# A change to a kernel

A Trainium2 kernel in Tile for eight cores. Each change is traced through the code before it is run; then its result is given, and at the end why.

## The inputs

From the reference program:

~~~python
D_MODEL = 1024
BATCH = 1
SEQ = 256
DEPTH = 2
CTX_LEN = 256
GRID_W = 64
N_Q_HEADS = 8
N_KV_HEADS = 2
HEAD_DIM = 64
ATTN_WIDTH = N_Q_HEADS * HEAD_DIM
KV_WIDTH = N_KV_HEADS * HEAD_DIM
Q_BLOCK = 128
ROPE_THETA = 10000.0
LRU_WIDTH = 512
LRU_BLOCKS = 8
LRU_BLOCK = LRU_WIDTH // LRU_BLOCKS
CONV_WIDTH = 4
LRU_C = 8.0
N_DIRS = 2
MIX_WIDTH = ATTN_WIDTH + LRU_WIDTH
IN_WIDTH = ATTN_WIDTH + 2 * KV_WIDTH + 2 * LRU_WIDTH
N_EXPERTS = 16
N_EXPERT_GROUPS = 4
EXPERTS_PER_GROUP = N_EXPERTS // N_EXPERT_GROUPS
TOP_K = 2
D_EXPERT = 512
N_MOD = 6
NORM_EPS = 1e-6
kernel_name = "hybrid_gqa_rglru_grouped_moe_dit"
_drawn_inputs = setup_float32
def setup_float32(seed: int = 0) -> dict:
    key = jax.random.key(0)
    ks = jax.random.split(key, 32)
    f32 = jnp.float32
    D = D_MODEL
    def nrm(k, shape, scale):
        return jax.random.normal(k, shape, f32) * scale
    a_pow = jax.random.uniform(ks[16], (DEPTH, N_DIRS, LRU_WIDTH), f32, minval=0.9, maxval=0.999)
    a_base = a_pow ** (1.0 / LRU_C)
    lru_lambda = jnp.log(a_base) - jnp.log1p(-a_base)
    return {
        "x": nrm(ks[0], (BATCH, SEQ, D), 1.0),
        "c": nrm(ks[1], (BATCH, D), 1.0),
        "ctx": nrm(ks[2], (BATCH, CTX_LEN, D), 1.0),
        "c_ctx": nrm(ks[3], (D,), 1.0),
        "ada_w": nrm(ks[4], (DEPTH, D, N_MOD * D), 0.5 * D ** -0.5),
        "ada_b": nrm(ks[5], (DEPTH, N_MOD * D), 0.02),
        "norm1_g": 1.0 + nrm(ks[6], (DEPTH, D), 0.02),
        "w_in": nrm(ks[7], (DEPTH, D, IN_WIDTH), D ** -0.5),
        "q_norm_g": 1.0 + nrm(ks[8], (DEPTH, HEAD_DIM), 0.02),
        "k_norm_g": 1.0 + nrm(ks[9], (DEPTH, HEAD_DIM), 0.02),
        "conv_w": nrm(ks[10], (DEPTH, CONV_WIDTH, LRU_WIDTH), CONV_WIDTH ** -0.5),
        "conv_b": nrm(ks[11], (DEPTH, LRU_WIDTH), 0.02),
        "lru_wa": nrm(ks[12], (DEPTH, N_DIRS, LRU_BLOCKS, LRU_BLOCK, LRU_BLOCK), LRU_BLOCK ** -0.5),
        "lru_ba": nrm(ks[13], (DEPTH, N_DIRS, LRU_WIDTH), 0.1),
        "lru_wx": nrm(ks[14], (DEPTH, N_DIRS, LRU_BLOCKS, LRU_BLOCK, LRU_BLOCK), LRU_BLOCK ** -0.5),
        "lru_bx": nrm(ks[15], (DEPTH, N_DIRS, LRU_WIDTH), 0.1),
        "lru_lambda": lru_lambda,
        "attn_out_g": 1.0 + nrm(ks[17], (DEPTH, ATTN_WIDTH), 0.02),
        "lru_out_g": 1.0 + nrm(ks[18], (DEPTH, LRU_WIDTH), 0.02),
        "w_out": nrm(ks[19], (DEPTH, MIX_WIDTH, D), MIX_WIDTH ** -0.5),
        "norm2_g": 1.0 + nrm(ks[20], (DEPTH, D), 0.02),
        "router_w": nrm(ks[21], (D, N_EXPERTS), D ** -0.5),
        "router_b": nrm(ks[22], (N_EXPERTS,), 0.01),
        "exp_w_gate": nrm(ks[23], (DEPTH, N_EXPERTS, D, D_EXPERT), D ** -0.5),
        "exp_w_up": nrm(ks[24], (DEPTH, N_EXPERTS, D, D_EXPERT), D ** -0.5),
        "exp_w_down": nrm(ks[25], (DEPTH, N_EXPERTS, D_EXPERT, D), D_EXPERT ** -0.5),
        "final_g": 1.0 + nrm(ks[26], (D,), 0.02),
    }
def setup_float32(seed=0):
    import zlib
    import numpy as np
    out = dict(_drawn_inputs(seed))
    spreads = {}
    factors = {'q_norm_g': 4.987,
     'k_norm_g': 3.853,
     'lru_ba': 8.0,
     'attn_out_g': 2.997,
     'lru_out_g': 4.079,
     'final_g': 2.777}
    for name, (base, spread) in spreads.items():
        noise = np.random.default_rng([zlib.crc32(name.encode()), seed]).standard_normal(out[name].shape)
        drawn = base * np.exp(spread * noise) if base else spread * noise
        out[name] = __import__('jax').numpy.asarray(drawn.astype(out[name].dtype))
    for name, factor in factors.items():
        out[name] = (out[name] * factor).astype(out[name].dtype)
    return out
def setup_inputs():
    return {k: jnp.asarray(v).astype(jnp.bfloat16) for k, v in setup_float32(0).items()}
~~~

## The kernel

This version passes the check below. Parts that the changes do not touch are left out, as marked.

~~~python
import numpy as np
from concourse import mybir
import concourse.bass as bass
BF = mybir.dt.bfloat16
F16 = mybir.dt.float16
F32 = mybir.dt.float32
U32 = mybir.dt.uint32
A = mybir.AluOpType
AF = mybir.ActivationFunctionType
X = mybir.AxisListType.X
CORES = [list(range(8))]
ALL = ("core_a", "core_b", "hbm")
EPS = 1e-6
LNEXP = "natural_log_exp_and_others"
# ... lines 15 to 44 left out
def kernel(tc, ins, outs):
    nc = tc.nc
    V, S, G, PE, SP = nc.vector, nc.scalar, nc.gpsimd, nc.tensor, nc.sync
# ... lines 48 to 63 left out
    def after(dma, *marks):
        for m in marks:
            tc.add_manual_dep(dma.ins, m.ins.name, SYNC, reason="pacing of a bulk load")
        return dma
    with (
        tc.sbuf_pool(name="cst", bufs=1) as C,
        tc.sbuf_pool(name="wts", bufs=1) as W,
        tc.sbuf_pool(name="big", bufs=1) as B,
        tc.sbuf_pool(name="tmp", bufs=1) as T,
        tc.psum_pool(name="ps", bufs=8) as PS,
        tc.manual_schedule(engines={mybir.EngineType.PE, mybir.EngineType.DVE, mybir.EngineType.Activation}),
    ):
        def ps(shape=(128, 512), dt=F32):
            return PS.tile(list(shape), dt, name="ps", tag="ps")
        def warm(n, rows=None):
            pw = ps()
            for i in range(n):
                PE.matmul(pw[:], lhsT=idb, rhs=ada0[:, 0:512], start=True, stop=True)
        crow = C.tile([2, 128], BF, name="crow")
        cb16 = C.tile([128, 256], BF, name="cb16")
        idb = cb16[:, 0:128]
        bdt = cb16[:, 128:256]
        ada0 = W.tile([128, 2048], BF, name="ada0")
        xt = T.tile([128, 4, 1024], BF, name="xt", tag="hid")
        p1 = C.tile([128, 128], BF, name="p1")
        p2 = C.tile([42, 128], BF, name="p2")
        V.memset(p2[:], 0.0)
        SP.dma_start(out=crow[0:1, :], in_=ins["c_ctx"][:].rearrange("(o n) -> o n", o=1))
# ... lines 92 to 97 stand in the diff
        SP.dma_start(out=xt[:, 2:4], in_=ins["x"][0].rearrange("(t p) d -> p t d", p=128))
        S.dma_start(out=p1[112:128, :], in_=ins["norm2_g"].rearrange("l (b p) -> (l b) p", p=128))
        def load_win(l, cols=range(5), w=None, marks=()):
            if w is None:
                w = W.tile([128, 8, 5, 64], BF, name=f"win{l}", tag="win", bufs=2)
            src = ins["w_in"][l].rearrange("(k p) c -> p k c", p=128)
            offs = [pid * 64, kv * 64 + 512, kv * 64 + 640, pid * 64 + 768, pid * 64 + 1280]
            for i in cols:
# ... lines 106 to 112 stand in the diff
        SP.dma_start(out=p2[40:42, 0:64], in_=ins["conv_b"][:, :])
        SP.dma_start(out=p2[0:16, 0:64], in_=ins["attn_out_g"].rearrange("l (r p) -> (l r) p", p=64))
        SP.dma_start(out=p2[0:16, 64:128], in_=ins["lru_out_g"].rearrange("l (r p) -> (l r) p", p=64))
        SP.dma_start(out=p2[16:24, :], in_=ins["final_g"].rearrange("(b p) -> b p", p=128))
        rows = C.tile([1, 272], BF, name="rows")
        rows3 = rows[:, 0:256].rearrange("o (l a p) -> o l a p", l=2, a=2)
        SP.dma_start(out=rows3[:, :, 0], in_=ins["q_norm_g"][:, :].unsqueeze(0))
        SP.dma_start(out=rows3[:, :, 1], in_=ins["k_norm_g"][:, :].unsqueeze(0))
        SP.dma_start(out=rows[:, 256:272], in_=ins["router_b"].rearrange("(o n) -> o n", o=1))
        cf32 = C.tile([128, 272], F32, name="cf32")
        SP.dma_start(out=cf32[:], in_=c_f32[:, :])
        rope = cf32[:, 0:256].rearrange("p (a b c) -> p a b c", a=2, b=2)
        iot = cf32[:, 256:272]
        def load_ada(l, *marks):
            n = 4096 if l == 0 else 6144
            w = W.tile([128, 6144], BF, name=f"ada{l}r", tag="adar")
            for o in range(0, n, 2048):
                after(SP.dma_start(out=w[:, o:o + 2048], in_=ins["ada_w"][l, :, 6144 - n + o:6144 - n + o + 2048]), *marks)
            return w
        def load_wout(l, *marks):
            w = W.tile([128, 8, 1024], BF, name="wout", tag="wout")
            for h in range(2):
                after(SP.dma_start(out=w[h * 64:h * 64 + 64],
                                   in_=ins["w_out"][l, h * 512:h * 512 + 512, :].rearrange("(r p) c -> p r c", p=64)), *marks)
            return w
        def load_up(l, e, *marks):
            ws = []
            for nm, key in (("wg", "exp_w_gate"), ("wu", "exp_w_up")):
                w = W.tile([128, 8, 512], BF, name=nm + str(e), tag=nm + str(e))
                after(SP.dma_start(out=w[:], in_=ins[key][l, e].rearrange("(k p) c -> p k c", p=128)), *marks)
                ws.append(w)
            return ws
        def load_down(l, e, *marks):
            w = W.tile([128, 4, 1024], BF, name="wd" + str(e), tag="wd" + str(e))
            after(SP.dma_start(out=w[:], in_=ins["exp_w_down"][l, e].rearrange("(k p) c -> p k c", p=128)), *marks)
            return w
        S.preload_act_table_set("exp_and_others")
        pc = ps((128, 2), BF)
        PE.transpose(pc[:], crow[:], idb[0:2, 0:2])
        cT = C.tile([128, 2], F32, name="cT")
# ... lines 153 to 164 stand in the diff
        eps = epst[:, 0:1]
        def rsqrt(out, in_, n):
# ... lines 167 to 176 stand in the diff
            mark = V.tensor_add(mp[:].rearrange("p (b s) -> p b s", s=2), hi[:], pm[:, :, 2:4])
            return mp, mark
        def mod_gather(name, mp, nblk):
            mr = T.tile([128, 8, nblk * 2], F32, name="mr" + name, tag="mr")
            with tc.collective(replica_groups=CORES, shared_outs=[mr[:]], sems=1) as cc:
                inc = cc.remote_dma_broadcast_einops(mr[:], mp[:], remote_sem=cc.sems[0], repeat="R p f -> S p R f")
                cc.wait_inc(cc.sems[0], inc or 16, acquire=[mr[:]])
            return mr
        def mod_sum(name, mr, nblk, b0):
            ms = T.tile([128, nblk * 2], F32, name="ms" + name, tag="ms")
            V.tensor_reduce(ms[:], mr[:].rearrange("p r f -> p f r"), axis=X, op=A.add)
            dst = mod[:].rearrange("p l m b s -> p (l m b) s")[:, b0:b0 + nblk, :]
            return V.tensor_add(dst, ms[:].rearrange("p (b s) -> p b s", s=2),
                                prm[:, b0:b0 + nblk].unsqueeze(2).to_broadcast([128, nblk, 2]))
        idh = C.tile([128, 128], F16, name="idh")
        G.tensor_copy(idh[:], idb)
        idf = C.tile([128, 128], F32, name="idf")
# ... lines 194 to 201 stand in the diff
        prm = C.tile([128, 128], F32, name="prm")
        V.tensor_copy(prm[:], pt[:])
        ss4 = T.tile([128, 4], F32, name="ss4")
        for t in range(4):
            sqx = T.tile([128, 1024], BF, name="sqx", tag="ti" if t % 2 else "tr")
            if t != 1:
                S.activation(sqx[:], xt[:, t], AF.Square, accum_out=ss4[:, t:t + 1])
            else:
                V.scalar_tensor_tensor(out=sqx[:], in0=xt[:, t], scalar=1.0, in1=xt[:, t], op0=A.mult, op1=A.mult,
                                       accum_out=ss4[:, t:t + 1])
        rs4 = T.tile([128, 4], F32, name="rs4")
        rsqrt(rs4[:], ss4[:], 1024)
        drs = T.tile([128, 4, 128], F16, name="drs", tag="qT")
        for t in range(4):
            V.tensor_scalar(out=drs[:, t], in0=idb, scalar1=rs4[:, t:t + 1], scalar2=None, op0=A.mult)
        mark_e1 = mod_sum("a", mra, 16, 0)
# ... lines 218 to 239 stand in the diff
        def proj_k(l, hB, k, pqs):
            for s in (1, 0):
                for t in range(2):
                    PE.matmul(pqs[s][:, t, 0:192], lhsT=hB[:, k, s, t * 128:t * 128 + 128],
                              rhs=win[l][:, k, 0:3, :].rearrange("p a b -> p (a b)"),
                              start=(k == 0 and t == 0), stop=(k == 7 and t == 1))
        pqs0 = [ps((128, 2, 256)) for s in range(2)]
        hB0 = T.tile([128, 8, 2, 256], F16, name="hB", tag="ys")
        for k in range(8):
            px = ps((128, 4, 128))
            for t in range(4):
                PE.matmul(px[:, t], lhsT=xt[:, t, k * 128:k * 128 + 128], rhs=drs[:, t], start=True, stop=True)
# ... lines 252 to 254 left out
            S.activation(hB0[:, k, 0], pxs[:, 0], AF.Identity, scale=am0[:, k, 0:1], bias=mod[:, 0, 0, k, 0:1])
            V.tensor_scalar(out=hB0[:, k, 1], in0=pxs[:, 1], scalar1=am0[:, k, 1:2],
                            scalar2=mod[:, 0, 0, k, 1:2], op0=A.mult, op1=A.add)
        proj_k(0, hB0, 7, pqs0)
        wax = C.tile([128, 2, 2, 128], BF, name="wax")
        G.memset(wax[:], 0.0)
        for d in range(2):
            for i, nm in enumerate(("lru_wa", "lru_wx")):
                SP.dma_start(out=wax[d * 64:d * 64 + 64, :, i, d * 64:d * 64 + 64],
                             in_=ins[nm][:, d, 0].rearrange("l p c -> p l c"))
        ada_r = [load_ada(0, mark_e1), None]
        xo = C.tile([64, 1024], BF, name="xo")
        SP.dma_start(out=xo[0:32, :], in_=ins["ctx"][0, bass.ds(pid * 32, 32), :])
        SP.dma_start(out=xo[32:64, :], in_=ins["x"][0, bass.ds(pid * 32, 32), :])
        rwb = C.tile([128, 8, 16], BF, name="rwb")
        SP.dma_start(out=rwb[:], in_=ins["router_w"].rearrange("(k p) e -> p k e", p=128))
        selt = C.tile([16, 2, 128], F16, name="selt")
        SP.dma_start(out=selt[:], in_=c_sel[bass.ds(pid, 1), :, :, :].rearrange("o a b c -> (o a) b c"))
        wout = [load_wout(0, mark_e1), None]
        wgu = [[load_up(0, 0, mark_e1), None], [None, None]]
# ... lines 275 to 280 stand in the diff
                o = l * 128 + qk * 64
                g = gq[:, o:o + 64]
                G.tensor_mul(cg[:, :, qk, :], rope[:, 0], g.unsqueeze(1).to_broadcast([128, 2, 64]))
                g4 = g.rearrange("p (a b c) -> p a b c", a=2, b=2)
                s4v = rope[:, 1].rearrange("p t (a b c) -> p t a b c", a=2, b=2)
                o4 = sg[:, :, qk, :].rearrange("p t (a b c) -> p t a b c", a=2, b=2)
                for t in range(2):
                    for b in range(2):
# ... lines 289 to 306 stand in the diff
        def late_setup():
            G.tensor_copy(outg[:], prm2[:, 0:16].rearrange("p (l r) -> p l r", l=2))
            G.tensor_copy(rw[:], rwb[:])
            px = ps((128, 8, 64), BF)
# ... lines 311 to 316 stand in the diff
        V.tensor_copy(gq[:], pb[:])
        rb = gq[0:64, 256:272]
        layer_tables(0)
        def bc_mod(v, s0):
            ns = 2 - s0
            return v[:, :, s0:2].unsqueeze(3).to_broadcast([128, v.shape[1], ns, 32])
        def xview(t, s0):
            return t[:, :, s0 * 32:64].rearrange("p b (s t) -> p b s t", t=32)
        def norm_stats(s0):
            nt = 64 - 32 * s0
            sq = T.tile([128, 8, nt], BF, name="nsq", tag="nsq")
            pn = ps((128, nt))
            for hf in range(2):
                bs = slice(hf * 4, hf * 4 + 4)
                S.activation(sq[:, bs], xT[:, bs, s0 * 32:64], AF.Square)
                for b in range(hf * 4, hf * 4 + 4):
                    PE.matmul(pn[:], lhsT=onesb[:], rhs=sq[:, b, :], start=(b == 0), stop=(b == 7))
            rs = T.tile([128, nt], F32, name="nrs", tag="nrs")
            rsqrt(rs[:], pn[:], 1024)
            return rs
        def modulated(l, mi, goff, s0, out16, outf=None):
            nt = 64 - 32 * s0
            ns = 2 - s0
            am = T.tile([128, 8, 2], F32, name="am", tag="am")
            V.scalar_tensor_tensor(out=am[:], in0=mod[:, l, mi + 1], scalar=1.0,
                                   in1=prm[:, goff + l * 8:goff + l * 8 + 8].unsqueeze(2).to_broadcast([128, 8, 2]),
                                   op0=A.add, op1=A.mult)
            hx = T.tile([128, 8, nt], F32, name="hx", tag="hx")
            hv = hx[:].rearrange("p b (s t) -> p b s t", t=32)
            rs = norm_stats(s0)
            V.tensor_mul(hv, xview(xT, s0), bc_mod(am, s0))
            V.tensor_mul(hx[:], hx[:], rs[:].unsqueeze(1).to_broadcast([128, 8, nt]))
            fv = lambda o: o[:].rearrange("p b (s t) -> p b s t", t=32)
            V.tensor_add(fv(out16), hv, bc_mod(mod[:, l, mi], s0))
            if outf is not None:
                V.tensor_add(fv(outf), hv, bc_mod(mod[:, l, mi], s0))
# ... lines 353 to 361 left out
                inc = cc.remote_dma_broadcast_einops(ev[:], mine, remote_sem=cc.sems[0], rearrange="R p S f -> S p R f")
                cc.wait_inc(cc.sems[0], inc or 16, acquire=[ev[:]])
            return ev
        mrs = []
        def mixer(l, hB, pqs):
            last = l == 1
            s0 = 1 if last else 0
            nq = 64 - 32 * s0
            w = win[l]
            pg = ps((128, 2, 256))
            for k in range(8):
# ... lines 373 to 479 stand in the diff
                    h = kk % 2
                    PE.matmul(pS[:, h, :], lhsT=qT[:, 1, kk * 128:kk * 128 + 128], rhs=qT[:, 0, s * 256:s * 256 + 256],
                              start=True, stop=True)
# ... lines 483 to 504 stand in the diff
                    PE.matmul(pO[:, b - 2 * s0, :], lhsT=pT[:, 2 * s + kk, t * 128:t * 128 + 128], rhs=va[:, kk, :],
                              start=(kk == 0), stop=(kk == n - 1))
            zr = T.tile([128, nb], F32, name="zr", tag="zr")
            V.reciprocal(zr[:], pO[:, :, 64])
            on = T.tile([128, nb, 64], F16, name="on", tag="on")
            V.tensor_mul(on[:], pO[:, :, 0:64], zr[:].unsqueeze(2).to_broadcast([128, nb, 64]))
            pOT = ps((64, nb, 128), F16)
# ... lines 512 to 519 stand in the diff
            s0 = 1 if last else 0
            nq = 64 - 32 * s0
            if l == 0:
                hB, pqs = hB0, pqs0
# ... lines 524 to 529 stand in the diff
                pqs = [ps((128, 2, 256)) for s in range(2)]
                warm(8)
                for b in range(8):
                    for s in (1, 0):
                        (S.copy if s == 0 and b % 2 else V.tensor_copy)(hB[:, b, s].rearrange("p (r t) -> p r t", t=32),
                                                                       hsrc[:, b, s])
                    proj_k(1, hB, b, pqs)
            mix = mixer(l, hB, pqs)
            mr = alltoall("mixr", mix[:], nq, F16)
            if l == 0:
                mod_sum("b", mrs[0], 32, 16)
# ... lines 541 to 543 left out
            V.tensor_mul(mn[:], mr[:], outg[:, l].unsqueeze(2).to_broadcast([128, 8, nq]))
            sq = T.tile([128, 8, nq], BF, name="mixsq", tag="nsq")
            mark = S.activation(sq[:], mr[:], AF.Square)
            if l == 0:
                wgu[0][1] = load_up(0, 1, mark)
            pn = ps((128, nq))
            for r in range(8):
                PE.matmul(pn[:], lhsT=bdt[:], rhs=sq[:, r, :], start=(r == 0), stop=(r == 7))
            rs = T.tile([128, nq], F32, name="mrs", tag="nrs")
            rsqrt(rs[:], pn[:], 512)
            mh = T.tile([128, 8, nq], F16, name="mh", tag="mh")
            V.tensor_mul(mh[:], mn[:], rs[:].unsqueeze(1).to_broadcast([128, 8, nq]))
            wo = wout[l]
            for hf in range(2):
                bs = slice(hf * 4, hf * 4 + 4)
                po = ps((128, 4, nq))
                for b in range(hf * 4, hf * 4 + 4):
                    for r in range(8):
                        PE.matmul(po[:, b % 4, :], lhsT=wo[:, r, b * 128:b * 128 + 128], rhs=mh[:, r, :], start=(r == 0),
                                  stop=(r == 7))
                tt = T.tile([128, 4, nq], F32, name="tt", tag="tt", bufs=2)
                V.tensor_mul(tt[:].rearrange("p b (s t) -> p b s t", t=32), po[:].rearrange("p b (s t) -> p b s t", t=32),
                             bc_mod(mod[:, l, 2, bs], s0))
                V.tensor_add(xT[:, bs, s0 * 32:64], xT[:, bs, s0 * 32:64], tt[:])
            h2f = T.tile([128, 8, nq], F32, name="h2f", tag="h2f")
            h2h = T.tile([128, 8, nq], F16, name="h2h", tag="h16")
            modulated(l, 3, 112, s0, h2h, h2f)
            h2A = allgather("hA", h2h[:].rearrange("p b t -> p (b t)"), 8 * nq, F16)
# ... lines 572 to 596 left out
            V.tensor_add(bi[:], bi[:], pen[:].unsqueeze(2).to_broadcast([nq, 4, 4]))
# ... lines 598 to 601 left out
            V.tensor_scalar(out=oh[:], in0=iot[0:nq, :], scalar1=fi[:, 0:1], scalar2=None, op0=A.is_equal)
            V.scalar_tensor_tensor(out=oh[:], in0=iot[0:nq, :], scalar=fi[:, 1:2], in1=oh[:], op0=A.is_equal, op1=A.add)
            V.tensor_mul(oh[:], oh[:], sc[:])
            wsum = T.tile([nq, 1], F32, name="wsum", tag="wsum")
            V.tensor_reduce(wsum[:], oh[:], axis=X, op=A.add)
            V.reciprocal(wsum[:], wsum[:])
            V.tensor_scalar(out=oh[:], in0=oh[:], scalar1=wsum[:], scalar2=None, op0=A.mult)
            pct = ps((16, nq))
            PE.transpose(pct[:], oh[:], idf[0:nq, 0:nq])
            cmb = T.tile([16, nq], F16, name="cmb", tag="cmb")
            mark_h2 = V.tensor_copy(cmb[:], pct[:])
            cA = allgather("cA", cmb[:], nq, F16, part=16)
            NT = 8 * nq
            if l == 0:
                wdn[0] = [load_down(0, e, mark_h2) for e in range(2)]
                ada_r[1] = load_ada(1, mark_h2)
# ... lines 618 to 620 left out
            cb = T.tile([128, 2, NT], F16, name="cb", tag="cb")
            for e in range(2):
                pcb = ps((128, NT))
                PE.matmul(pcb[:], lhsT=selt[:, e, :], rhs=cA[:].rearrange("p r t -> p (r t)"), start=True, stop=True)
                mark_cb = S.activation(cb[:, e, :], pcb[:], AF.Copy, scale=0.5)
            hid = T.tile([128, 8, NT], F16, name="hid", tag="hid")
            for e in range(2):
                for m in range(4):
                    pgt = ps((128, NT))
                    for k in range(8):
                        PE.matmul(pgt[:], lhsT=wgu[l][e][0][:, k, m * 128:m * 128 + 128], rhs=h2v[:, k], start=(k == 0), stop=(k == 7))
                    pup = ps((128, NT))
                    for k in range(8):
                        PE.matmul(pup[:], lhsT=wgu[l][e][1][:, k, m * 128:m * 128 + 128], rhs=h2v[:, k], start=(k == 0), stop=(k == 7))
                    ft = T.tile([128, NT], F32, name="ft", tag="ft", bufs=2)
                    S.activation(ft[:], pgt[:], AF.Tanh, scale=0.5)
                    V.scalar_tensor_tensor(out=ft[:], in0=ft[:], scalar=1.0, in1=pgt[:], op0=A.add, op1=A.mult)
                    fu = T.tile([128, NT], F16, name="fu", tag="fu", bufs=2)
# ... lines 639 to 645 stand in the diff
            yrs = []
            for hf in range(2):
                ys = T.tile([128, 8, 4, nq], F16, name="ys", tag="ys" if hf == 0 else "ys2")
                for b4 in range(4):
                    b = hf * 4 + b4
                    py = ps((128, NT))
                    for j in range(8):
                        PE.matmul(py[:], lhsT=wdn[l][j // 4][:, j % 4, b * 128:b * 128 + 128], rhs=hid[:, j, :],
                                  start=(j == 0), stop=(j == 7))
                    (S.copy if b % 2 else V.tensor_copy)(ys[:, :, b4, :], py[:].rearrange("p (r t) -> p r t", r=8))
                if l == 0 and hf == 0:
                    mod_sum("c", mrc, 48, 48)
                yrs.append(alltoall("yr%d" % hf, ys[:].rearrange("p r b t -> p r (b t)"), 4 * nq, F16))
            for hf in range(2):
                py = ps((128, 4 * nq))
                for r in range(8):
                    PE.matmul(py[:], lhsT=idh[:], rhs=yrs[hf][:, r, :], start=(r == 0), stop=(r == 7))
                bs = slice(hf * 4, hf * 4 + 4)
                tt = T.tile([128, 4, nq], F32, name="tt", tag="tt", bufs=2)
                V.tensor_mul(tt[:].rearrange("p b (s t) -> p b s t", t=32),
                             py[:].rearrange("p (b s t) -> p b s t", b=4, t=32), bc_mod(mod[:, l, 5, bs], s0))
                mark_y = V.tensor_add(xT[:, bs, s0 * 32:64], xT[:, bs, s0 * 32:64], tt[:])
# ... lines 668 to 671 left out
        V.tensor_mul(fx[:], xT[:, :, 32:64], prm2[:, 16:24].unsqueeze(2).to_broadcast([128, 8, 32]))
        fb = T.tile([128, 8, 32], BF, name="fb", tag="h16")
        V.tensor_mul(fb[:], fx[:], rs[:].unsqueeze(1).to_broadcast([128, 8, 32]))
        ob = T.tile([32, 1024], BF, name="ob")
        pf = ps((32, 8, 128), BF)
        for b in range(8):
            PE.transpose(pf[:, b, :], fb[:, b, :], idb)
        for hlf in range(2):
            (S.copy if hlf else V.tensor_copy)(ob[:, hlf * 512:hlf * 512 + 512],
                                               pf[:, hlf * 4:hlf * 4 + 4].rearrange("p b c -> p (b c)"))
        oA = W.tile([32, 8, 1024], BF, name="oA", tag="wout")
# ... lines 683 to 685 left out
        SP.dma_start(out=outs[0][0].rearrange("(r p) d -> p r d", r=8), in_=oA[:])
~~~

## The check

Each version is built for the chip and then run in the instruction-level simulator with its race detector on. The run must end, and the outputs must be finite and agree with the reference within bounds. A version can fail by a data race, a semaphore race, a deadlock, NaN or inf, wrong values, a read of memory that it has not written, or a refusal by the build. The simulator fills memory that was never written with NaN and refuses most reads of bytes that still belong to an earlier tile. Tile gives a tile its slot at its first write; tiles of one tag take their slots in the order in which the code first writes them, while other ready work may be reordered; a deadlock over slots is found when the kernel is built.

## Change 1, to the kernel above

~~~diff
--- before.py
+++ after.py
@@ -92,6 +92,8 @@
         S.dma_start(out=crow[1:2, :], in_=ins["c"][:, :])
         S.dma_start(out=cb16[:], in_=c_b16[:, :])
         SP.dma_start(out=ada0[:], in_=ins["ada_w"][0, :, 0:2048])
+        p3 = C.tile([2, 128], BF, name="p3")
+        S.dma_start(out=p3[:], in_=ins["lru_lambda"].rearrange("l d p -> l (d p)"))
         S.dma_start(out=p1[0:96, :], in_=ins["ada_b"].rearrange("l (b p) -> (l b) p", p=128))
         SP.dma_start(out=xt[:, 0:2], in_=ins["ctx"][0].rearrange("(t p) d -> p t d", p=128))
         S.dma_start(out=p1[96:112, :], in_=ins["norm1_g"].rearrange("l (b p) -> (l b) p", p=128))
@@ -106,7 +108,6 @@
                 after(SP.dma_start(out=w[:, :, i, :], in_=src[:, :, bass.ds(offs[i], 64)]), *marks)
             return w
         win = [load_win(0, range(3)), None]
-        SP.dma_start(out=p2[28:30, :], in_=ins["lru_lambda"].rearrange("l d p -> l (d p)"))
         SP.dma_start(out=p2[24:26, :], in_=ins["lru_ba"].rearrange("l d p -> l (d p)"))
         SP.dma_start(out=p2[26:28, :], in_=ins["lru_bx"].rearrange("l d p -> l (d p)"))
         SP.dma_start(out=p2[32:40, 0:64], in_=ins["conv_w"].rearrange("l j p -> (l j) p"))
@@ -153,12 +154,22 @@
         V.tensor_copy(cT[:], pc[:])
         th = T.tile([128, 2], F32, name="th")
         S.activation(th[:], cT[:], AF.Tanh, scale=0.5)
+        sp4 = C.tile([128, 2], F32, name="sp4")
+        sn4 = C.tile([128, 2], F32, name="sn4")
+        plam = ps((128, 2), BF)
+        PE.transpose(plam[:], p3[:], idb[0:2, 0:2])
+        lt = T.tile([128, 2], F32, name="lt")
         S.preload_act_table_set(LNEXP)
+        S.activation(lt[:], plam[:], AF.Abs)
+        S.activation(lt[:], lt[:], AF.Exp, scale=-1.0)
+        S.activation(lt[:], lt[:], AF.Ln, bias=1.0)
         V.tensor_scalar(out=th[:], in0=th[:], scalar1=0.5, scalar2=0.5, op0=A.mult, op1=A.add)
         V.tensor_mul(cT[:], cT[:], th[:])
         chl = C.tile([128, 4], F16, name="chl")
         V.tensor_copy(chl[:, 0:2], cT[:])
         V.tensor_sub(chl[:, 2:4], cT[:], chl[:, 0:2])
+        mhalf = C.tile([128, 4], F32, name="mhalf")
+        G.memset(mhalf[:], -0.5)
         epst = C.tile([128, 2], F32, name="epst")
         V.memset(epst[:, 0:1], EPS)
         V.memset(epst[:, 1:2], 1e-30)
@@ -167,10 +178,12 @@
             S.activation(out, in_, AF.Ln, scale=1.0 / n, bias=epst[0:in_.shape[0], 0:1])
             S.activation(out, out, AF.Exp, scale=-0.5)
         mod = C.tile([128, 2, 6, 8, 2], F32, name="mod")
-        def mod_partial(name, w, nblk):
+        def mod_matmuls(w, nblk):
             pm = ps((128, nblk, 4))
             for i in range(nblk):
                 PE.matmul(pm[:, i, :], lhsT=w[:, i * 128:i * 128 + 128], rhs=chl[:], start=True, stop=True)
+            return pm
+        def mod_pack(name, pm, nblk):
             hi = T.tile([128, nblk, 2], F32, name="mhi" + name, tag="mhi")
             V.tensor_copy(hi[:], pm[:, :, 0:2])
             mp = C.tile([128, nblk * 2], F32, name="mp" + name)
@@ -194,8 +207,9 @@
         G.tensor_copy(idf[:], idb)
         onesb = C.tile([128, 128], BF, name="onesb")
         G.memset(onesb[:], 1.0)
-        mpa, mark_mp = mod_partial("a", ada0, 16)
+        mpa, mark_mp = mod_pack("a", mod_matmuls(ada0, 16), 16)
         mra = mod_gather("a", mpa, 16)
+        warm(10)
         load_win(0, range(3, 5), win[0], [mark_mp])
         pt = ps((128, 128), BF)
         PE.transpose(pt[:], p1[:], idb[:])
@@ -218,22 +232,9 @@
         am0 = T.tile([128, 8, 2], F32, name="am", tag="am")
         V.scalar_tensor_tensor(out=am0[:], in0=mod[:, 0, 1], scalar=1.0,
                                in1=prm[:, 96:104].unsqueeze(2).to_broadcast([128, 8, 2]), op0=A.add, op1=A.mult)
-        warm(11)
-        V.tensor_copy(p2[32:42, 64:128], p2[32:42, 0:64])
-        pt = ps((128, 42), BF)
-        PE.transpose(pt[:], p2[:], idb[0:42, 0:42])
-        prm2 = C.tile([128, 42], F32, name="prm2")
-        V.tensor_copy(prm2[:], pt[:])
-        hb = C.tile([128, 4], F32, name="hb")
-        V.tensor_scalar(out=hb[:], in0=prm2[:, 24:28], scalar1=0.5, scalar2=None, op0=A.mult)
-        sp4 = C.tile([128, 2], F32, name="sp4")
-        sn4 = C.tile([128, 2], F32, name="sn4")
-        lt = T.tile([128, 2], F32, name="lt")
-        S.activation(lt[:], prm2[:, 28:30], AF.Abs)
-        S.activation(lt[:], lt[:], AF.Exp, scale=-1.0)
-        S.activation(lt[:], lt[:], AF.Ln, bias=1.0)
+        S.preload_act_table_set("exp_and_others")
         lr = T.tile([128, 2], F32, name="lr")
-        V.tensor_scalar(out=lr[:], in0=prm2[:, 28:30], scalar1=-1.0, scalar2=0.0, op0=A.mult, op1=A.max)
+        V.tensor_scalar(out=lr[:], in0=plam[:], scalar1=-1.0, scalar2=0.0, op0=A.mult, op1=A.max)
         V.tensor_add(lr[:], lr[:], lt[:])
         V.tensor_scalar(out=sp4[:], in0=lr[:], scalar1=4.0, scalar2=None, op0=A.mult)
         V.tensor_scalar(out=sn4[:], in0=lr[:], scalar1=-4.0, scalar2=None, op0=A.mult)
@@ -275,6 +276,18 @@
         wdn = [[None, None], [None, None]]
         CG, SG, dg = [], [], []
         def layer_tables(l):
+            d = C.tile([128, 5, 128], F16, name=f"dg{l}")
+            G.memset(d[:], 0.0)
+            for s in range(-2, 3):
+                if s + 2 <= 3:
+                    j = 32 + l * 4 + s + 2
+                    G.tensor_scalar(out=d[0:64, s + 2, :], in0=idb[0:64, :], scalar1=prm2[0:64, j:j + 1], scalar2=None,
+                                    op0=A.mult)
+                if 2 - s <= 3:
+                    j = 32 + l * 4 + 2 - s
+                    G.tensor_scalar(out=d[64:128, s + 2, :], in0=idb[64:128, :], scalar1=prm2[64:128, j:j + 1],
+                                    scalar2=None, op0=A.mult)
+            dg.append(d)
             cg = C.tile([128, 2, 2, 64], F32, name=f"cg{l}")
             sg = C.tile([128, 2, 2, 64], F32, name=f"sg{l}")
             for qk in range(2):
@@ -289,18 +302,6 @@
                         G.tensor_mul(o4[:, t, :, b], s4v[:, t, :, b], g4[:, :, 1 - b])
             CG.append(cg)
             SG.append(sg)
-            d = C.tile([128, 5, 128], F16, name=f"dg{l}")
-            G.memset(d[:], 0.0)
-            for s in range(-2, 3):
-                if s + 2 <= 3:
-                    j = 32 + l * 4 + s + 2
-                    V.tensor_scalar(out=d[0:64, s + 2, :], in0=idb[0:64, :], scalar1=prm2[0:64, j:j + 1], scalar2=None,
-                                    op0=A.mult)
-                if 2 - s <= 3:
-                    j = 32 + l * 4 + 2 - s
-                    V.tensor_scalar(out=d[64:128, s + 2, :], in0=idb[64:128, :], scalar1=prm2[64:128, j:j + 1],
-                                    scalar2=None, op0=A.mult)
-            dg.append(d)
         outg = C.tile([128, 2, 8], BF, name="outg")
         rw = C.tile([128, 8, 16], F32, name="rw")
         xT = C.tile([128, 8, 64], F32, name="xT")
@@ -311,6 +312,13 @@
             for b in range(8):
                 PE.transpose(px[:, b, :], xo[:, b * 128:(b + 1) * 128], idb[0:64, 0:64])
             S.copy(xT[:], px[:])
+        V.tensor_copy(p2[32:42, 64:128], p2[32:42, 0:64])
+        pt = ps((128, 42), BF)
+        PE.transpose(pt[:], p2[:], idb[0:42, 0:42])
+        prm2 = C.tile([128, 42], F32, name="prm2")
+        V.tensor_copy(prm2[:], pt[:])
+        hb = C.tile([128, 4], F32, name="hb")
+        V.tensor_scalar(out=hb[:], in0=prm2[:, 24:28], scalar1=0.5, scalar2=None, op0=A.mult)
         pb = ps((128, 272))
         PE.matmul(pb[:], lhsT=onesb[0:1, :], rhs=rows[:, 0:272], start=True, stop=True)
         gq = C.tile([128, 272], F32, name="gq")
@@ -373,107 +381,100 @@
                 PE.matmul(pg[:], lhsT=w[:, k, 3:5, :].rearrange("p a b -> p (a b)"), rhs=hB[:, k], start=(k == 0),
                           stop=(k == 7))
             if l == 0:
-                mpb, _ = mod_partial("b", ada_r[0], 32)
-                mrs.append(mod_gather("b", mpb, 32))
+                pmb = mod_matmuls(ada_r[0], 32)
+            warm(6)
+            up = T.tile([128, 2, 260], F16, name="up", tag="up")
+            G.memset(up[:, :, 0:2], 0.0)
+            G.memset(up[:, :, 258:260], 0.0)
             qT = T.tile([65, 2, 512], F16, name="qT", tag="qT")
             G.memset(qT[64:65, 1, :], 8.0)
             va = T.tile([128, 4, 65], F16, name="va", tag="va")
             G.memset(va[:, :, 64:65], 1.0)
-            qos = [None, None]
-            q4s, sss = [None, None], [None, None]
+            q4s, sss, qns = [None, None], [None, None], [None, None]
             for s in (1, 0):
                 q4s[s] = pqs[s][:, :, 0:128].rearrange("p t (a c) -> p t a c", a=2)
                 sq = T.tile([128, 2, 2, 64], F32, name="qsq", tag="qsq", bufs=2)
                 S.activation(sq[:], q4s[s], AF.Square)
                 sss[s] = T.tile([128, 2, 2], F32, name="qss", tag="qss", bufs=2)
                 V.tensor_reduce(sss[s][:], sq[:], axis=X, op=A.add)
-            rsqrt(sss[1][:], sss[1][:], 64)
-            rsqrt(sss[0][:], sss[0][:], 64)
-            up = T.tile([128, 2, 260], F16, name="up", tag="up")
-            V.memset(up[:, :, 0:2], 0.0)
-            V.memset(up[:, :, 258:260], 0.0)
-            S.copy(up[0:64, :, 2:258], pg[0:64])
-            V.tensor_copy(up[64:128, :, 2:258], pg[0:64, :, ::-1])
-            S.preload_act_table_set("exp_and_others")
+                G.tensor_scalar(out=sss[s][:], in0=sss[s][:], scalar1=1.0 / 64, scalar2=EPS, op0=A.mult, op1=A.add)
+                G.tensor_tensor(out=sss[s][:].rearrange("p a b -> p (a b)"), in0=sss[s][:].rearrange("p a b -> p (a b)"),
+                                in1=mhalf[:], op=A.pow)
+            lo = S.copy(up[0:64, :, 2:258], pg[0:64])
+            hi = V.tensor_copy(up[64:128, :, 2:258], pg[0:64, :, ::-1])
+            tc.declare_no_dep(hi.ins, lo.ins, reason="disjoint partitions")
+            u0 = 256 * s0
+            gh = T.tile([128, 512], F32, name="gh", tag="gh")
+            ghv = gh[64:128, u0:512]
+            S.activation(ghv, pg[64:128].rearrange("p s t -> p (s t)")[:, u0:512], AF.Copy, scale=0.5)
             for s in (1, 0):
-                S.copy(va[:, s * 2:s * 2 + 2, 0:64], pqs[s][:, :, 128:192])
-            for s in (1, 0):
-                qn = T.tile([128, 2, 2, 64], F32, name="qn", tag="qn", bufs=2)
-                V.tensor_mul(qn[:], q4s[s], sss[s][:].unsqueeze(3).to_broadcast([128, 2, 2, 64]))
-                qo = T.tile([128, 2, 2, 64], F16, name="qo", tag="qo", bufs=2)
-                if s == 0:
-                    G.tensor_mul(qo[:], qn[:], gq[:, l * 128:l * 128 + 128].rearrange("p (a c) -> p a c", a=2)
-                                 .unsqueeze(1).to_broadcast([128, 2, 2, 64]))
-                else:
-                    m1 = T.tile([128, 2, 2, 64], F32, name="m1", tag="m1")
-                    m2 = T.tile([128, 2, 2, 64], F32, name="m2", tag="m2")
-                    G.tensor_mul(m1[:], qn[:], CG[l][:])
-                    v5 = lambda t: t[:].rearrange("p t a (h b c) -> p (t a h) b c", h=2, b=2)
-                    for b in range(2):
-                        V.tensor_mul(v5(m2)[:, :, b], v5(qn)[:, :, 1 - b], v5(SG[l])[:, :, b])
-                    V.tensor_add(qo[:], m1[:], m2[:])
-                qos[s] = qo
-            pts = [None, None]
+                qns[s] = T.tile([128, 2, 2, 64], F32, name="qn", tag="qn", bufs=2)
+                V.tensor_mul(qns[s][:], q4s[s], sss[s][:].unsqueeze(3).to_broadcast([128, 2, 2, 64]))
+            qol = T.tile([128, 2, 2, 64], F16, name="qo", tag="qo", bufs=2)
+            m1 = T.tile([128, 2, 2, 64], F32, name="m1", tag="m1")
+            m2 = T.tile([128, 2, 2, 64], F32, name="m2", tag="m2")
+            G.tensor_mul(m1[:], qns[1][:], CG[l][:])
+            v5 = lambda t: t[:].rearrange("p t a (h b c) -> p (t a h) b c", h=2, b=2)
+            for b in range(2):
+                V.tensor_mul(v5(m2)[:, :, b], v5(qns[1])[:, :, 1 - b], v5(SG[l])[:, :, b])
+            qoc = T.tile([128, 2, 2, 64], F16, name="qo", tag="qo", bufs=2)
+            G.tensor_mul(qoc[:], qns[0][:], gq[:, l * 128:l * 128 + 128].rearrange("p (a c) -> p a c", a=2)
+                         .unsqueeze(1).to_broadcast([128, 2, 2, 64]))
+            V.tensor_add(qol[:], m1[:], m2[:])
+            qos = [qoc, qol]
             def qk_transposes(s):
-                pts[s] = ps((64, 2, 2, 128), F16)
+                pt_ = ps((64, 2, 2, 128), F16)
                 for a in range(2):
                     for t in range(2):
-                        PE.transpose(pts[s][:, a, t, :], qos[s][:, t, a, :], idh[:])
-                (S.copy if s else V.tensor_copy)(qT[0:64, :, s * 256:s * 256 + 256],
-                                                 pts[s][:].rearrange("p a t c -> p a (t c)"))
-            qk_transposes(1)
+                        PE.transpose(pt_[:, a, t, :], qos[s][:, t, a, :], idh[:])
+                (S.copy if s else V.tensor_copy)(qT[0:64, :, s * 256:s * 256 + 256], pt_[:].rearrange("p a t c -> p a (t c)"))
             pcv = ps((128, 2, 256))
+            pga, pgx = ps((128, 2, 256)), ps((128, 2, 256))
+            ucv = T.tile([128, 2, 256], F16, name="ucv", tag="ucv")
+            t32 = lambda nm: T.tile([128, 2, 256], F32, name=nm, tag=nm)
+            tr, aa, tl, ti, a2, g1, g2 = [t32(n) for n in ("tr", "aa", "tl", "ti", "a2", "g1", "g2")]
             for s in range(2):
                 for i in range(5):
                     PE.matmul(pcv[:, s, :], lhsT=dg[l][:, i, :], rhs=up[:, s, i:i + 256], start=(i == 0), stop=(i == 4))
+                S.activation(ucv[:, s], pcv[:, s], AF.Identity, bias=prm2[:, 40 + l:41 + l])
+            for s in range(2):
+                PE.matmul(pga[:, s], lhsT=wax[:, l, 0, :], rhs=ucv[:, s], start=True, stop=True)
+                PE.matmul(pgx[:, s], lhsT=wax[:, l, 1, :], rhs=ucv[:, s], start=True, stop=True)
+            qk_transposes(1)
             qk_transposes(0)
-            ucv = T.tile([128, 512], F16, name="ucv", tag="ucv")
-            S.activation(ucv[:], pcv[:].rearrange("p s t -> p (s t)"), AF.Identity, bias=prm2[:, 40 + l:41 + l])
-            pga = ps()
-            PE.matmul(pga[:], lhsT=wax[:, l, 0, :], rhs=ucv[:], start=True, stop=True)
-            pgx = ps()
-            PE.matmul(pgx[:], lhsT=wax[:, l, 1, :], rhs=ucv[:], start=True, stop=True)
-            u0 = 256 * s0
-            gb = pg[64:128].rearrange("p s t -> p (s t)")[:, u0:512]
-            g1 = T.tile([128, 512], F32, name="g1", tag="g1")
-            g1v = g1[64:128, u0:512]
-            S.activation(g1v, gb, AF.Square)
-            g2 = T.tile([128, 512], F32, name="g2", tag="g2")
-            g2v = g2[64:128, u0:512]
-            V.scalar_tensor_tensor(out=g2v, in0=g1v, scalar=1.0 / 0.044715, in1=gb, op0=A.add, op1=A.mult)
+            g1v = g1[:].rearrange("p s t -> p (s t)")[64:128, u0:512]
+            g2v = g2[:].rearrange("p s t -> p (s t)")[64:128, u0:512]
+            G.tensor_mul(g1v, ghv, ghv)
+            G.tensor_scalar(out=g1v, in0=g1v, scalar1=0.044715 * 8, scalar2=2.0, op0=A.mult, op1=A.add)
+            G.tensor_mul(g2v, g1v, ghv)
+            for s in range(2):
+                S.activation(tr[:, s], pga[:, s], AF.Tanh, scale=0.5, bias=hb[:, l:l + 1])
+                S.activation(aa[:, s], tr[:, s], AF.Exp, scale=sn4[:, l:l + 1], bias=sn4[:, l:l + 1])
+                S.activation(tl[:, s], tr[:, s], AF.Tanh, scale=sp4[:, l:l + 1], bias=sp4[:, l:l + 1])
+                V.tensor_mul(a2[:, s], aa[:, s], aa[:, s])
+                V.scalar_tensor_tensor(out=a2[:, s], in0=a2[:, s], scalar=1.0, in1=tl[:, s], op0=A.add, op1=A.mult)
+            for s in range(2):
+                S.activation(ti[:, s], pgx[:, s], AF.Tanh, scale=0.5, bias=hb[:, 2 + l:3 + l])
+            S.activation(g2v, g2v, AF.Tanh, scale=0.7978845608028654)
+            S.preload_act_table_set(LNEXP)
             mx = T.tile([128, 4], F32, name="mx", tag="mx")
-            if last:
-                V.memset(mx[:], 0.0)
-            for b in range(3, 2 * s0 - 1, -1):
-                nk = 256 if b < 2 else 512
-                pS = ps((128, nk))
-                PE.matmul(pS[:], lhsT=qT[0:64, 0, b * 128:b * 128 + 128], rhs=qT[0:64, 1, 0:nk], start=True, stop=True)
-                V.tensor_reduce(mx[:, b:b + 1], pS[:], axis=X, op=A.max)
-            tr = T.tile([128, 512], F32, name="tr", tag="tr")
-            S.activation(tr[:], pga[:], AF.Tanh, scale=0.5, bias=hb[:, l:l + 1])
-            aa = T.tile([128, 512], F32, name="aa", tag="aa")
-            S.activation(aa[:], tr[:], AF.Exp, scale=sn4[:, l:l + 1], bias=sn4[:, l:l + 1])
-            tl = T.tile([128, 512], F32, name="tl", tag="tl")
-            S.activation(tl[:], tr[:], AF.Tanh, scale=sp4[:, l:l + 1], bias=sp4[:, l:l + 1])
-            ti = T.tile([128, 512], F32, name="ti", tag="ti")
-            S.activation(ti[:], pgx[:], AF.Tanh, scale=0.5, bias=hb[:, 2 + l:3 + l])
-            S.activation(g2v, g2v, AF.Tanh, scale=0.044715 * 0.7978845608028654)
-            S.preload_act_table_set(LNEXP)
-            a2 = T.tile([128, 512], F32, name="a2", tag="a2")
-            V.tensor_mul(a2[:], aa[:], aa[:])
-            V.scalar_tensor_tensor(out=a2[:], in0=a2[:], scalar=1.0, in1=tl[:], op0=A.add, op1=A.mult)
             nmx = T.tile([128, 4], F16, name="nmx", tag="nmx")
-            V.tensor_scalar(out=nmx[:], in0=mx[:], scalar1=-0.125, scalar2=None, op0=A.mult)
             pm = ps((1, 4, 128))
-            for b in range(2 * s0, 4):
-                PE.matmul(pm[:, b, :], lhsT=nmx[:, b:b + 1], rhs=idh[:], start=True, stop=True)
-            V.tensor_copy(qT[64:65, 0, u0:512], pm[:].rearrange("o b t -> o (b t)")[:, u0:512])
-            V.scalar_tensor_tensor(out=ti[:], in0=ti[:], scalar=1.0, in1=ucv[:], op0=A.add, op1=A.mult)
-            V.scalar_tensor_tensor(out=g2v, in0=g2v, scalar=1.0, in1=gb, op0=A.add, op1=A.mult)
-            S.activation(a2[:], a2[:], AF.Ln, scale=0.25, bias=epst[:, 1:2])
-            S.activation(a2[:], a2[:], AF.Exp, scale=0.5)
+            for s in range(1, s0 - 1, -1):
+                for b in (2 * s, 2 * s + 1):
+                    nk = 256 if b < 2 else 512
+                    pS = ps((128, nk))
+                    PE.matmul(pS[:], lhsT=qT[0:64, 0, b * 128:b * 128 + 128], rhs=qT[0:64, 1, 0:nk], start=True, stop=True)
+                    V.tensor_reduce(mx[:, b:b + 1], pS[:], axis=X, op=A.max)
+                V.tensor_scalar(out=nmx[:, 2 * s:2 * s + 2], in0=mx[:, 2 * s:2 * s + 2], scalar1=-0.125, scalar2=None, op0=A.mult)
+                for b in (2 * s, 2 * s + 1):
+                    PE.matmul(pm[:, b, :], lhsT=nmx[:, b:b + 1], rhs=idh[:], start=True, stop=True)
+                V.tensor_copy(qT[64:65, 0, s * 256:s * 256 + 256], pm[:, 2 * s:2 * s + 2].rearrange("o b t -> o (b t)"))
+            def root(s):
+                S.activation(a2[:, s], a2[:, s], AF.Ln, scale=0.25, bias=epst[:, 1:2])
+                S.activation(a2[:, s], a2[:, s], AF.Exp, scale=0.5)
             pT = T.tile([128, 6, 256], F16, name="pT", tag="pT")
-            for s in range(s0, 2):
+            def probs(s):
                 for kk in range(2 + 2 * s):
                     if kk % 2 == 0:
                         pS = ps((128, 2, 256))
@@ -483,22 +484,32 @@
                     if h == 1:
                         k0 = 2 * s + kk - 1
                         S.activation(pT[:, k0:k0 + 2, :], pS[:], AF.Exp, scale=0.125)
+            root(0)
+            root(1)
+            for s in range(1, s0 - 1, -1):
+                probs(s)
+            for s in (1, 0):
+                S.copy(va[:, s * 2:s * 2 + 2, 0:64], pqs[s][:, :, 128:192])
+            for s in range(2):
+                G.tensor_scalar(out=ti[:, s], in0=ti[:, s], scalar1=1.0, scalar2=None, op0=A.add)
+                G.tensor_mul(ti[:, s], ti[:, s], ucv[:, s])
+            G.tensor_scalar(out=g2v, in0=g2v, scalar1=1.0, scalar2=None, op0=A.add)
+            G.tensor_mul(g2v, g2v, ghv)
             mix = T.tile([128, 8, nq], F16, name="mix", tag="mix")
             mv = mix[:].rearrange("p r (s t) -> p s r t", t=32)
-            V.tensor_mul(ti[:], ti[:], a2[:])
-            hh = T.tile([128, 512], F32, name="hh", tag="hh")
-            V.tensor_tensor_scan(out=hh[:], data0=aa[:], data1=ti[:], initial=0.0, op0=A.mult, op1=A.add)
             hs = T.tile([128, 2, 256], F32, name="hs", tag="hs")
-            hh3 = hh[:].rearrange("p (s t) -> p s t", s=2)
-            for s in range(s0, 2):
-                V.tensor_add(hs[64:128, s], hh3[0:64, s], hh3[64:128, s, ::-1])
-            for s in range(1, s0 - 1, -1):
-                V.scalar_tensor_tensor(out=mv[64:128, s - s0],
-                                       in0=g2[64:128, s * 256:s * 256 + 256].rearrange("p (r t) -> p r t", t=32), scalar=0.5,
-                                       in1=hs[64:128, s].rearrange("p (r t) -> p r t", t=32), op0=A.mult, op1=A.mult)
+            hh = T.tile([128, 2, 256], F32, name="hh", tag="g1")
+            for s in range(2):
+                V.tensor_mul(ti[:, s], ti[:, s], a2[:, s])
+                V.tensor_tensor_scan(out=hh[:, s], data0=aa[:, s], data1=ti[:, s],
+                                     initial=hh[:, 0, 255:256] if s else 0.0, op0=A.mult, op1=A.add)
+                if s >= s0:
+                    V.tensor_add(hs[64:128, s], hh[0:64, s], hh[64:128, s, ::-1])
+                    (V if s else G).tensor_mul(mv[64:128, s - s0], g2[64:128, s].rearrange("p (r t) -> p r t", t=32),
+                                               hs[64:128, s].rearrange("p (r t) -> p r t", t=32))
             nb = 4 - 2 * s0
             pO = ps((128, nb, 65))
-            for b in range(2 * s0, 4):
+            for b in range(3, 2 * s0 - 1, -1):
                 s, t = b // 2, b % 2
                 n = 2 + 2 * s
                 for kk in range(n):
@@ -512,8 +523,12 @@
             for i in range(nb):
                 PE.transpose(pOT[:, i, :], on[:, i, :], idh[:])
             for s in range(s0, 2):
-                S.copy(mv[0:64, s - s0], pOT[:, 2 * (s - s0):2 * (s - s0) + 2, :].rearrange("p a c -> p (a c)").rearrange(
-                    "p (r t) -> p r t", t=32))
+                (S.copy if s else V.tensor_copy)(
+                    mv[0:64, s - s0], pOT[:, 2 * (s - s0):2 * (s - s0) + 2, :].rearrange("p a c -> p (a c)").rearrange(
+                        "p (r t) -> p r t", t=32))
+            if l == 0:
+                mpb, _ = mod_pack("b", pmb, 32)
+                mrs.append(mod_gather("b", mpb, 32))
             return mix
         for l in range(2):
             last = l == 1
@@ -524,6 +539,7 @@
             else:
                 h16 = T.tile([128, 8, 64], F16, name="h16", tag="h16")
                 modulated(l, 0, 96, 0, h16)
+                S.preload_act_table_set("exp_and_others")
                 hA = allgather("hA", h16[:].rearrange("p b t -> p (b t)"), 512, F16)
                 hB = T.tile([128, 8, 2, 256], F16, name="hB", tag="ys")
                 hsrc = hA[:].rearrange("p r (b s t) -> p b s r t", b=8, s=2)
@@ -639,7 +655,7 @@
                     V.tensor_mul(fu[:], ft[:], pup[:])
                     G.tensor_mul(hid[:, e * 4 + m, :], fu[:], cb[:, e, :])
             if l == 0:
-                mpc, _ = mod_partial("c", ada_r[1], 48)
+                mpc, _ = mod_pack("c", mod_matmuls(ada_r[1], 48), 48)
                 mrc = mod_gather("c", mpc, 48)
                 wgu[1] = [load_up(1, e) for e in range(2)]
             S.preload_act_table_set(LNEXP)
~~~

### Trace

1. Hunks in order.
   - `p3` [2,128] BF takes `lru_lambda` by DMA; the load into `p2[28:30]` is removed.
   - `plam` (PSUM, tag `ps`) and `lt`, `sp4`, `sn4` move early. `mhalf` [128,4] is new.
   - `mod_partial` splits into `mod_matmuls` and `mod_pack`; `warm(10)` replaces `warm(11)`.
   - The `p2` transpose, `prm2` and `hb` move behind `late_setup`. A preload of `exp_and_others` is added.
   - The `dg` tables move from `V` to `G`.
   - Mixer: `pmb` is held to the end; pow replaces `rsqrt`; `declare_no_dep(hi, lo)` is added; gelu goes through `gh`; gates, scan and maxima are split per `s`; `hh` takes tag `g1`; `va` is copied late.
   - Layer 1 gains a preload; part "c" uses the split functions.

2. Lambda path. `S.dma_start(out=p3[:]...)` writes both rows of `p3`. `PE.transpose(plam[:], p3[:], idb[0:2, 0:2])` gives [128,2] in bf16, one aligned pair of 2-byte slots per partition. Column `l` is lambda of layer `l`, as `prm2[:, 28:30]` was. `Abs`, `Exp` and `Ln` follow the LNEXP preload. `lr` reads `plam` after `mod_sum("a")`, so its bank stays live across `pm`, `pw` and `pt`. That is about four banks of eight. Rows 28 and 29 of `p2` keep the memset zero, and nobody reads those columns any more.

3. Is `prm2` read before it is written? `layer_tables` and `late_setup` name it only inside their bodies. `layer_tables(0)` stands after `V.tensor_copy(prm2[:], pt[:])`. `hb` is first read in the mixer. This closes.

4. `dg` on `G`: operands are `idb`, `prm2` and `d`, all in SBUF, with input and output on the same partitions (0 to 63, or 64 to 127). Each GpSimd core therefore reads only partitions it owns. The memset and the later writes are dependencies on one tile.

5. PSUM slots in mixer l=0, in first-write order: `pqs[1]`, `pqs[0]`, `pg`, `pmb`, then `pw`, which frees after its matmuls. Next come `pcv`, `pga`, `pgx`, and two `pt_`.
   With `pg` still live that would be nine at the second `pt_`. However, `pg` frees after `lo`, `hi` and the `ghv` activation. These precede the `pt_` copies on their engines and need nothing from the later matmuls.
   At the maxima: `pqs` twice, `pmb`, `pga`, `pgx`, `pS`, `pS`, `pm` make eight. The next `pS` waits for a `V.tensor_reduce` already ahead of it in order. `pm` is first written after two `pS`, again without a cycle. `pO` and `pOT` come after the `va` copies release `pqs`. No deadlock shows.

6. RMS by pow: `sss` is scaled by 1/64, EPS is added, then raised to `mhalf` = -0.5. The flat shape is [128,4] on both sides and everything is in SBUF. The values are positive, so no NaN arises. The Trainium skill does not say whether GpSimd takes a pow, so legality stays open but nothing points against it.

7. The copies out of `pg`:
   `lo = S.copy(up[0:64, :, 2:258], pg[0:64])`
   `hi = V.tensor_copy(up[64:128, :, 2:258], pg[0:64, :, ::-1])`
   `tc.declare_no_dep(hi.ins, lo.ins, reason="disjoint partitions")`
   The destinations are indeed disjoint: partitions 0 to 63 against 64 to 127. Are the sources? Both read `pg[0:64]`. `pg` is [128,2,256] F32, 2 KiB per partition, one bank. The two reads therefore share that bank in quadrants 0 and 1.
   The Trainium skill's PSUM page states that a ScalarE read and a VectorE read of one bank × quadrant at the same time raise `PSUM_COLLISION`, reads against reads included, with wrong data for the readers.

8. Does another edge order `lo` and `hi`? On Activation: `Square` for s=1, `Square` for s=0, then `lo`. On DVE: the reduce for s=1, the reduce for s=0, then `hi`. The last reduce needs the last `Square`, which stands before `lo`, not after it.
   `hi` waits for the last `pg` matmul and that reduce. `lo` waits for the same matmul and follows the `Square`. The memsets of `up` on `G` touch other columns. No wait leads from `lo` to `hi` or back, once the declared pair is dropped.

9. Can they overlap in time? `lo` has 512 fp32 elements per partition from PSUM: (172 + 512)/1.2 is about 570 ns. The reduce over 256 elements takes roughly (58 + 256)/0.96, about 330 ns, after the same `Square` that frees Activation. If `pg` is ready, `hi` starts while `lo` still reads. If `pg` is the late one, both start on the same matmul's completion. Either way the reads meet. The same lines run in both layers. What `declare_no_dep` removes is not printed beyond its name and pair; its printed reason covers `up`, not `pg`.

10. `ghv` reads `pg[64:128]`, quadrants 2 and 3, on Activation behind `lo`. Its pair with `hi` is not declared free, and the quadrants differ. This does not add a fault.

11. Gelu: with gh = gb/2, `g1v` = 8·0.044715·gh² + 2, and times gh gives gb + 0.044715·gb³. Tanh with scale 0.79788, plus 1, times gh is the old value with its 0.5 included. The final multiply drops the 0.5 accordingly. Values agree.

12. Scan: s=0 starts at 0.0, s=1 at `hh[:, 0, 255:256]`, which equals the old 512-long scan. That column is written by the previous DVE instruction, a tracked dependency. `hh` on tag `g1` first writes after `G.tensor_mul(g2v, g1v, ghv)`, the last read of `g1`. For l=1, s=0 is still scanned, and `a2[:, 0]` and `ti[:, 0]` are written for it.

13. Softmax for l=1: `nmx[:, 2:4]`, `pm[:, 2:4]` and `qT[64:65, 0, 256:512]` are written, and of `qT[64:65, 0]` only 256:512 is read by `probs(1)`. `pO` runs b=3 then 2, slots 1 and 0, each group finished before the next start.

14. Tables: Tanh and Exp run under `exp_and_others`, loaded early for l=0 and after `modulated` for l=1; Ln runs after LNEXP. `mod_gather("b")` precedes `mod_sum("b", mrs[0], ...)`. New tag `gh` takes 2 KiB and tag `hh` gives 2 KiB back.

15. Everything but step 7 closes, apart from the unprinted rule on GpSimd pow. The forecast is a PSUM bank conflict between `lo` and `hi` on `pg[0:64]`, met first in layer 0. The remaining doubt is whether the declaration really drops the bank order and whether the detector counts two reads.

Verdict before the run: it fails with a data race (chance of passing: 42 in 100).

### Result

The version failed with a data race.

~~~text
concourse.bass_interp.WorkerRaceCondition: Worker process crashed during simulation: 1 (exit code 1), 2 (exit code 1), 3 (exit code 1), 4 (exit code 1), 5 (exit code 1), 6 (exit code 1), 7 (exit code 1), 8 (exit code 1)
Worker 1 raised bass_rust.PsumBankConflict: PSUM bank conflict (core 0): DVE READ(ps_403) and the earlier Activation READ(ps_403) both use PSUM bank 5, partitions 0-31, and nothing orders them: the earlier instruction is Activation instruction #26 and engine DVE is only synchronized with Activation instructions through #25. Two engines may not access one 2048-byte PSUM bank within the same 32-partition quadrant at the same time, reads included and whether or not their bytes overlap (here partitions 0-63 on Activation and 0-63 on DVE): the bank is one single-ported RAM per partition and the har [cut]
Prior Instruction I-471 : ACT TensorCopy wait:S[PE_88]>=103 out=[dt.float16@up_452_set+2:[[520, 64], [260, 2], [1, 256]]] in=[dt.float32@ps_403_set:[[512, 64], [1, 512]]]  update:S[Activation_88]++1 layer=timed_kernel
Current Instruction I-472 : DVE TensorCopy wait:S[PE_88]>=103 out=[dt.float16@up_452_set+33282:[[520, 64], [260, 2], [1, 256]]] in=[dt.float32@ps_403_set+255:[[512, 64], [256, 2], [-1, 256]]]  update:S[DVE_88]++1 layer=timed_kernel
Prior Instruction Traceback:
File "kernel.py", line 553, in kernel
mix = mixer(l, hB, pqs)
File "kernel.py", line 403, in mixer
lo = S.copy(up[0:64, :, 2:258], pg[0:64])
~~~

## Trying a fix

Step 7 found it: `lo` and `hi` are I-471 and I-472, both reading `ps_403` (`pg`) in bank 5; DVE is synchronized only through Activation #25, not #26. The message is cut. Dropping `declare_no_dep`, the only printed one, restores the order and keeps the copies.

~~~diff
--- before.py
+++ after.py
@@ -401,7 +401,6 @@
                 G.tensor_tensor(out=sss[s][:].rearrange("p a b -> p (a b)"), in0=sss[s][:].rearrange("p a b -> p (a b)"),
                                 in1=mhalf[:], op=A.pow)
-            lo = S.copy(up[0:64, :, 2:258], pg[0:64])
-            hi = V.tensor_copy(up[64:128, :, 2:258], pg[0:64, :, ::-1])
-            tc.declare_no_dep(hi.ins, lo.ins, reason="disjoint partitions")
+            S.copy(up[0:64, :, 2:258], pg[0:64])
+            V.tensor_copy(up[64:128, :, 2:258], pg[0:64, :, ::-1])
             u0 = 256 * s0
             gh = T.tile([128, 512], F32, name="gh", tag="gh")
~~~

Without the declaration Tile's bank tracking makes the DVE read of `pg[0:64]` wait for the Activation copy, in both layers. The new edge points forward in code order, and `lo` needs nothing from DVE after `hi`, so no cycle arises. No tile or byte is added. What remains is a later fault that the stop in layer 0 hid, such as the GpSimd pow, the split scan or the reuse of tag `g1`; the trace closes the last two. Chance of passing: 86 in 100.

The patched version passed the check.

The run confirms that removing the declaration cures the fault: the patched version passed, though it was not run on a chip. `hi` now waits for `lo`, which the shared bank and quadrants require, so no more order is added than needed. The patch gives up the declared overlap of the two copies and keeps the rest of the change. No other printed line carries such a declaration.

## Why change 1 failed

Two engines may not access one PSUM bank within one 32-partition quadrant at once, reads included, as the Trainium skill's PSUM page says. Before the change the same two copies stood without a declaration, and Tile's own bank order kept them apart. A chip would be harmed where the reads overlap: that page measured such a pair returning wrong data.

The trace in hindsight. The forecast was right. Step 7 decided it by testing the declaration's reason against the sources, and step 8 by finding no other edge. The result settles step 15's doubt: the declaration did drop the order, and two reads count.

Step 5's count of eight at the maxima is one too many: `pm` needs the `V.tensor_reduce` of both s=1 `pS`, which stand on DVE behind the `a2` instructions for s=1, and these already need `tr[:, 1]`, the last read of `pga`. Its "nine at the second `pt_`" is one too many: it still counts `pcv`, but the `pga` matmul for s=1, which stands before the transposes on the tensor engine, already needs `ucv[:, 1]`, the last read of `pcv`. With `pg` still live the count there is eight, so the conclusion stands.

Step 12 is false in "written by the previous DVE instruction": `V.tensor_mul(ti[:, s], ti[:, s], a2[:, s])` for s=1 stands between the two scans, and in layer 0 `V.tensor_add(hs[64:128, s], ...)` does too. The dependency is on the tile `hh` and is tracked all the same.

Step 14's "Tanh and Exp run under `exp_and_others`" holds, of the Exp, for the gates only: the Exp in `root` and `probs` follows `S.preload_act_table_set(LNEXP)`, a set that also holds exp. Step 4's "only partitions it owns" is wrong for partitions 64 to 127: a Pool compute instruction counts its cores from the operand's start partition, so another core than the one that cleared those partitions writes them. The dependency on the tile `d`, which the step also names, is what orders the memset before those writes. Step 9's durations rest on cost formulas and were not needed. Step 6 left GpSimd pow open; the patched version keeps those lines and passed, so the check accepts them.

To carry over. Where a change declares two instructions on different engines independent because their outputs are disjoint, check their inputs too: two reads of one PSUM bank in the same quadrant still need an order.
